# A change to a kernel

A Trainium2 kernel in Tile for eight cores. Each change is traced through the code before it is run; then its result is given, and at the end why.

## The inputs

From the reference program:

~~~python
D_MODEL = 1024
BATCH = 1
SEQ = 256
DEPTH = 1
D_MIX = D_MODEL
N_ATTN_HEADS = 8
ATTN_HEAD_DIM = 64
D_ATTN = N_ATTN_HEADS * ATTN_HEAD_DIM
D_POOL = D_MIX - D_ATTN
POOL_WINDOWS = (2, 4, 8, 16)
N_POOL_GROUPS = len(POOL_WINDOWS)
POOL_GROUP_DIM = D_POOL // N_POOL_GROUPS
D_IN = 3 * D_ATTN + D_POOL
MOBA_BLOCK = 256
MOBA_TOPK = 3
Q_CHUNK = 32
N_MEM = 256
XA_HEADS = 4
XA_HEAD_DIM = D_MODEL // XA_HEADS
D_FF = 2816
MACARON_WEIGHT = 0.5
RMS_EPS = 1e-6
kernel_name = "hybrid_moba_pool_macaron_block"
_drawn_inputs = setup_float32
def setup_float32(seed: int = 0) -> dict:
    key = jax.random.key(0)
    ks = jax.random.split(key, 24)
    def nrm(k, shape, fan_in):
        return jax.random.normal(k, shape, jnp.float32) * fan_in ** -0.5
    def gain(k, shape):
        return 1.0 + 0.1 * jax.random.normal(k, shape, jnp.float32)
    L = DEPTH
    return {
        "x": jax.random.normal(ks[0], (BATCH, SEQ, D_MODEL), jnp.float32),
        "mem": jax.random.normal(ks[1], (BATCH, N_MEM, D_MODEL), jnp.float32),
        "ffn1_pre_g": gain(ks[2], (L, D_MODEL)),
        "ffn1_w_gate": nrm(ks[3], (L, D_MODEL, D_FF), D_MODEL),
        "ffn1_w_up": nrm(ks[4], (L, D_MODEL, D_FF), D_MODEL),
        "ffn1_w_down": nrm(ks[5], (L, D_FF, D_MODEL), D_FF),
        "ffn1_post_g": gain(ks[6], (L, D_MODEL)),
        "mix_pre_g": gain(ks[7], (L, D_MODEL)),
        "w_in": nrm(ks[8], (L, D_MODEL, D_IN), D_MODEL),
        "pool_w": nrm(ks[9], (L, N_POOL_GROUPS, POOL_GROUP_DIM, POOL_GROUP_DIM), POOL_GROUP_DIM),
        "pool_scale": gain(ks[10], (L, D_POOL)),
        "w_out": nrm(ks[11], (L, D_MIX, D_MODEL), D_MIX),
        "mix_post_g": gain(ks[12], (L, D_MODEL)),
        "xa_pre_g": gain(ks[13], (L, D_MODEL)),
        "mem_g": gain(ks[14], (L, D_MODEL)),
        "xa_wq": nrm(ks[15], (L, D_MODEL, XA_HEADS * XA_HEAD_DIM), D_MODEL),
        "xa_wkv": nrm(ks[16], (L, D_MODEL, 2 * XA_HEADS * XA_HEAD_DIM), D_MODEL),
        "xa_wo": nrm(ks[17], (L, XA_HEADS * XA_HEAD_DIM, D_MODEL), XA_HEADS * XA_HEAD_DIM),
        "xa_post_g": gain(ks[18], (L, D_MODEL)),
        "ffn2_pre_g": gain(ks[19], (L, D_MODEL)),
        "ffn2_w_gate": nrm(ks[20], (L, D_MODEL, D_FF), D_MODEL),
        "ffn2_w_up": nrm(ks[21], (L, D_MODEL, D_FF), D_MODEL),
        "ffn2_w_down": nrm(ks[22], (L, D_FF, D_MODEL), D_FF),
        "ffn2_post_g": gain(ks[23], (L, D_MODEL)),
    }
def setup_float32(seed=0):
    import zlib
    import numpy as np
    out = dict(_drawn_inputs(seed))
    spreads = {}
    factors = {}
    for name, (base, spread) in spreads.items():
        noise = np.random.default_rng([zlib.crc32(name.encode()), seed]).standard_normal(out[name].shape)
        drawn = base * np.exp(spread * noise) if base else spread * noise
        out[name] = __import__('jax').numpy.asarray(drawn.astype(out[name].dtype))
    for name, factor in factors.items():
        out[name] = (out[name] * factor).astype(out[name].dtype)
    return out
def setup_inputs():
    return {k: jnp.asarray(v).astype(jnp.bfloat16) for k, v in setup_float32(0).items()}
~~~

## The kernel

This version passes the check below.

~~~python
import numpy as np
import ml_dtypes
import concourse.bass as bass
from concourse import mybir
BF = mybir.dt.bfloat16
F32 = mybir.dt.float32
ALU = mybir.AluOpType
ACT = mybir.ActivationFunctionType
AX = mybir.AxisListType
EPS = 1e-6
C8 = ("core_a", "core_b", "hbm")
C4 = ("core_a", "core_b")
FW = (128, 128, 96)
NH, TW, OW = 2, 128, 16
def input_shard_spec():
    return {
        "ffn1_w_gate": (None, None, C8),
        "ffn1_w_up": (None, None, C8),
        "ffn1_w_down": (None, C8, None),
        "ffn2_w_gate": (None, None, C8),
        "ffn2_w_up": (None, None, C8),
        "ffn2_w_down": (None, C8, None),
        "pool_w": (None, C4, None, "hbm"),
        "pool_scale": (None, C8),
        "xa_wq": (None, None, C4),
        "xa_wo": (None, C4, None),
    }
def _tables():
    s = np.arange(256)[:, None]
    t = np.arange(256)[None, :]
    pool = np.zeros((8, 256, 256), np.float32)
    for c in range(8):
        w = (2, 4, 8, 16)[c // 2]
        inside = (s <= t) & (s > t - w)
        pool[c] = np.where(inside, 1.0 / np.minimum(t + 1, w), 0.0) - (s == t)
    bias = np.zeros((8, 256, 256), np.float32)
    q, k = s, t
    for h in range(8):
        slope = 2.0 ** (-(h + 1))
        bias[h] = np.where(k <= q, -slope * (q - k), -1e30)
    return pool.astype(ml_dtypes.bfloat16), bias.astype(ml_dtypes.bfloat16)
def kernel(tc, ins, outs):
    nc = tc.nc
    V, S, T, G = nc.vector, nc.scalar, nc.tensor, nc.gpsimd
    pool_np, bias_np = _tables()
    pool_tab = nc.inline_tensor(pool_np.reshape(8 * 256, 256), name="pooltab")
    bias_tab = nc.inline_tensor(bias_np.reshape(8 * 256, 256), name="biastab")
    ident_tab = nc.inline_tensor(np.eye(128, dtype=ml_dtypes.bfloat16), name="identtab")
    pid = nc.partition_id()
    SYNC = mybir.DependencyInfo(mybir.DependencyClass.Sync, mybir.DependencyReason.DATA)
    ET = mybir.EngineType
    H = range(2)
    with (
        tc.sbuf_pool(name="w", bufs=1) as wp,
        tc.sbuf_pool(name="a", bufs=1) as ap_,
        tc.sbuf_pool(name="t", bufs=4) as tp,
        tc.psum_pool(name="ps", bufs=1) as pp,
    ):
        def bank(shape, dt=F32):
            return pp.tile(shape, dt, name="bank", tag="bank", bufs=7)
        first = {}
        def mm(tile, out, lhsT, rhs, stop):
            f = first.get(id(tile))
            i = T.matmul(out, lhsT=lhsT, rhs=rhs, start=f is None, stop=stop, skip_group_check=True)
            if f is None:
                first[id(tile)] = (i, tile)
            return i
        def rbuf(name, f, dt=BF):
            return ap_.tile([128, 8, f], dt, name=name)
        bufs = {}
        for h in H:
            for n in ("a2a0", "ag0", "a2a1", "ag2", "a2a3"):
                bufs[n, h] = rbuf(f"{n}_{h}", 128)
            bufs["ago", h] = ap_.tile([64, 8, 256], BF, name=f"ago_{h}")
            for n in ("rb1", "rb3"):
                bufs[n, h] = rbuf(f"{n}_{h}", OW, F32)
        xin = ap_.tile([128, 2, 8, 128], BF, name="xin")
        rin = ap_.tile([128, 2, 8, OW], F32, name="rin")
        for h in H:
            bufs["ag1", h] = xin[:, h]
            bufs["rb2", h] = rin[:, h]
        bufs["a2a2"] = rbuf("a2a2", 128)
        keys = list(bufs)
        def full(b):
            return b if isinstance(b, bass.AP) else b[:]
        trig = {}
        with (
            tc.collective(replica_groups=[list(range(8))], shared_outs=[full(bufs[k]) for k in keys], sems=len(keys)) as cc,
            tc.manual_schedule(engines={ET.PE, ET.DVE, ET.Activation, ET.SP, ET.Pool}),
        ):
            sem = dict(zip(keys, cc.sems))
            def send(key, src, **pattern):
                d = full(bufs[key])
                inc = cc.remote_dma_broadcast_einops(d, src, remote_sem=sem[key], **pattern)
                for i in reversed(nc.cur_bb.bb.instructions):
                    if "Hostgen" in type(i).__name__:
                        trig[key] = i
                        break
                cc.wait_inc(sem[key], inc, acquire=[d])
                return bufs[key]
            def gather(key, src):
                return send(key, src, repeat="R p f -> S p R f")
            def alltoall(key, src):
                return send(key, src, rearrange="R p S f -> S p R f")
            x_tm = wp.tile([128, 2, 1024], BF, name="x_tm")
            ident = wp.tile([128, 128], BF, name="ident")
            g1row = wp.tile([8, 128], BF, name="g1row")
            xo_tm = wp.tile([32, 1024], BF, name="xo_tm")
            S.preload_act_table_set("natural_log_exp_and_others")
            S.dma_start(out=ident[:], in_=ident_tab[:, :])
            S.dma_start(out=g1row[:], in_=ins["ffn1_pre_g"][0].rearrange("(r c) -> r c", r=8))
            xv = ins["x"][0].rearrange("(a p) d -> p a d", p=128)
            for h in H:
                nc.sync.dma_start(out=x_tm[:, h, :], in_=xv[:, h, :])
            zero = wp.tile([128, 512], BF, name="zero")
            V.memset(zero[:], 0.0)
            psrow = wp.tile([1, 128], BF, name="psrow")
            V.memset(psrow[:], 0.0)
            grow = wp.tile([64, 128], BF, name="grow")
            gnames = ["ffn1_post_g", "mix_pre_g", "mix_post_g", "xa_pre_g", "xa_post_g", "ffn2_pre_g", "ffn2_post_g", "mem_g"]
            for i, n in enumerate(gnames):
                G.dma_start(out=grow[8 * i : 8 * i + 8, :], in_=ins[n][0].rearrange("(r c) -> r c", r=8))
            G.dma_start(out=psrow[:, 64:128], in_=ins["pool_scale"][:, :])
            def ld(out, in_, after=None):
                i = nc.sync.dma_start(out=out, in_=in_)
                if after is not None:
                    tc.add_manual_dep(i.ins, after.name, SYNC, reason="pace")
                return i
            def load_gu(n, step, after=None):
                wg = wp.tile([128, 8, 352], BF, name=f"wg{n}")
                wu = wp.tile([128, 8, 352], BF, name=f"wu{n}")
                gv = ins[f"ffn{n}_w_gate"][0].rearrange("(k p) f -> p k f", p=128)
                uv = ins[f"ffn{n}_w_up"][0].rearrange("(k p) f -> p k f", p=128)
                for k in range(0, 8, step):
                    ld(wg[:, k : k + step, :], gv[:, k : k + step, :], after)
                    ld(wu[:, k : k + step, :], uv[:, k : k + step, :], after)
                return wg, wu
            def load_d(n, after=None):
                wd = wp.tile([128, 3, 1024], BF, name=f"wd{n}")
                dv = ins[f"ffn{n}_w_down"][0]
                for i, fw in enumerate(FW):
                    ld(wd[0:fw, i, :], dv[i * 128 : i * 128 + fw, :], after)
                return wd
            wg1, wu1 = load_gu(1, 2)
            wd1 = load_d(1)
            for h in H:
                S.dma_start(out=xo_tm[16 * h : 16 * h + 16, :], in_=ins["x"][0][bass.ds(pid * 16 + h * 128, 16), :])
            wi = ins["w_in"][0].rearrange("(k p) n -> p k n", p=128)
            wqk = wp.tile([128, 8, 128], BF, name="wqk")
            wvp = wp.tile([128, 8, 192], BF, name="wvp")
            ld(wqk[:, :, 0:64], wi[:, :, bass.ds(pid * 64, 64)])
            ld(wqk[:, :, 64:128], wi[:, :, bass.ds(pid * 64 + 512, 64)])
            ld(wvp[:, :, 0:64], wi[:, :, bass.ds(pid * 64 + 1024, 64)])
            ld(wvp[:, :, 64:192], wi[:, :, bass.ds((pid // 2) * 128 + 1536, 128)])
            bias = wp.tile([128, 2, 256], BF, name="bias")
            ptab = wp.tile([128, 2, 256], BF, name="ptab")
            pw = wp.tile([128, 64], BF, name="pw")
            wo1 = wp.tile([128, 1024], BF, name="wo1")
            m_tm = wp.tile([128, 2, 1024], BF, name="m_tm")
            wk_ = wp.tile([128, 8, 256], BF, name="wk_")
            wv_ = wp.tile([128, 8, 256], BF, name="wv_")
            wq = wp.tile([128, 8, 256], BF, name="wq")
            wo = wp.tile([128, 2, 1024], BF, name="wo")
            def load_tabs(after):
                ld(bias[:], bias_tab[bass.ds(pid * 256, 256), :].rearrange("(a p) t -> p a t", p=128), after)
                ld(ptab[:], pool_tab[bass.ds(pid * 256, 256), :].rearrange("(a p) t -> p a t", p=128), after)
                ld(pw[:], ins["pool_w"][0, 0], after)
            def load_wout(after):
                wov = ins["w_out"][0]
                ld(wo1[0:64, :], wov[bass.ds(pid * 64, 64), :], after)
                ld(wo1[64:128, :], wov[bass.ds(pid * 64 + 512, 64), :], after)
            def load_mem(after):
                for a in range(2):
                    ld(m_tm[:, a, :], ins["mem"][0][a * 128 : a * 128 + 128, :], after)
            def load_kv(after):
                kvv = ins["xa_wkv"][0].rearrange("(k p) n -> p k n", p=128)
                for w, off in ((wk_, 0), (wv_, 1024)):
                    for k in (0, 4):
                        ld(w[:, k : k + 4, :], kvv[:, k : k + 4, bass.ds((pid // 2) * 256 + off, 256)], after)
            def load_q(after):
                v = ins["xa_wq"][0].rearrange("(k p) n -> p k n", p=128)
                for k in (0, 4):
                    ld(wq[:, k : k + 4, :], v[:, k : k + 4, :], after)
            def load_o(after):
                for a in range(2):
                    ld(wo[:, a, :], ins["xa_wo"][0][a * 128 : a * 128 + 128, :], after)
            onesm = wp.tile([128, 128], BF, name="onesm")
            V.memset(onesm[:], 1.0 / 1024)
            ones = wp.tile([128, 128], BF, name="ones")
            V.memset(ones[:], 1.0)
            onef = wp.tile([1, 1], F32, name="onef")
            V.memset(onef[:], 1.0)
            epst = wp.tile([128, 2], F32, name="epst")
            V.memset(epst[:, 0:1], EPS)
            V.memset(epst[:, 1:2], 4 * EPS)
            wps = pp.tile([128, 512], F32, name="warm", tag="warm", bufs=1)
            def warm(n, cols=256):
                for _ in range(n):
                    T.matmul(wps[:, 0:cols], lhsT=zero[:, 0:128], rhs=zero[:, 0:cols], start=True, stop=True, skip_group_check=True)
            SETS = {"exp": "natural_log_exp_and_others", "silu": "silu_and_others"}
            tab = {"kind": "exp"}
            def use_table(kind):
                S.preload_act_table_set(SETS[kind])
                tab["kind"] = kind
            def phase(kind, i):
                assert tab["kind"] == kind
            def rsqrt(out, in_, half=False):
                l = tp.tile(list(in_.shape), F32, name="lnt")
                phase("exp", S.activation(l[:], in_, ACT.Ln, scale=4.0 if half else 1.0, bias=epst[:, 1:2] if half else epst[:, 0:1]))
                phase("exp", S.activation(out, l[:], ACT.Exp, scale=-0.5))
            warm(15)
            gps = bank([128, 8], BF)
            T.transpose(gps[:], g1row[:], ident[0:8, 0:8])
            g1 = wp.tile([128, 8], F32, name="g1")
            V.tensor_copy(out=g1[:], in_=gps[:])
            xg = ap_.tile([128, 8, 256], BF, name="xg0")
            for h in H:
                for q in range(2):
                    ps = bank([128, 4, 128], BF)
                    for k in range(4):
                        T.transpose(ps[:, k, :], x_tm[:, h, (4 * q + k) * 128 : (4 * q + k) * 128 + 128], ident[:])
                    for k in range(0, 4, 2):
                        kk = 4 * q + k
                        if h == 0 or k == 2:
                            V.tensor_tensor(xg[:, kk : kk + 2, h * 128 : h * 128 + 128], ps[:, k : k + 2, :], g1[:, kk : kk + 2].unsqueeze(2).to_broadcast([128, 2, 128]), ALU.mult)
                        else:
                            for e in range(2):
                                S.activation(xg[:, kk + e, h * 128 : h * 128 + 128], ps[:, k + e, :], ACT.Copy, scale=g1[:, kk + e : kk + e + 1])
                if h == 0:
                    warm(2)
            warm(1)
            junk = ap_.tile([128, 1024], BF, name="junk")
            dg = ap_.tile([128, 2, 128], BF, name="dg")
            for h in H:
                ss = tp.tile([128, 1], F32, name="ss0")
                S.activation(junk[:], x_tm[:, h, :], ACT.Square, scale=1.0 / 32, accum_out=ss[:])
                r0 = tp.tile([128, 1], F32, name="r0")
                rsqrt(r0[:], ss[:])
                V.tensor_scalar(dg[:, h, :], ident[:], r0[:], None, ALU.mult)
            use_table("silu")
            GI = {n: i for i, n in enumerate(gnames)}
            gt = wp.tile([128, 8, 8], F32, name="gt")
            gg = wp.tile([128, 3, 8], F32, name="gg")
            pscl = wp.tile([128, 1], F32, name="pscl")
            rb0 = ap_.tile([128, 2, 128], F32, name="rb0")
            x0 = ap_.tile([128, 2, 8, OW], F32, name="x0")
            xcur = [x0]
            def gain(n):
                return gt[:, GI[n], :].unsqueeze(2).to_broadcast([128, 8, OW])
            def setup_late():
                ps = bank([128, 256])
                T.matmul(ps[:], lhsT=ones[:], rhs=dg[:].rearrange("p h t -> p (h t)"), start=True, stop=True)
                V.tensor_copy(out=rb0[:].rearrange("p h t -> p (h t)"), in_=ps[:])
                gps = bank([128, 64], BF)
                T.transpose(gps[:], grow[:], ident[0:64, 0:64])
                V.tensor_copy(out=gt[:].rearrange("p a b -> p (a b)"), in_=gps[:])
                gps = bank([128, 1], BF)
                T.transpose(gps[:], psrow[:], ident[0:1, 0:1])
                V.tensor_copy(out=pscl[:], in_=gps[:])
                ps = bank([128, 8, 32], BF)
                for k in range(8):
                    T.transpose(ps[:, k, :], xo_tm[:, k * 128 : k * 128 + 128], ident[0:32, 0:32])
                V.tensor_copy(out=x0[:].rearrange("p h k t -> p k h t"), in_=ps[:].rearrange("p k (h t) -> p k h t", h=2))
                for i in range(3):
                    V.tensor_tensor(gg[:, i, :], gt[:, 2 * i, :], gt[:, 2 * i + 1, :], ALU.mult)
            def gate_up(accs, i, u, k, rhs, wg, wu, n):
                fw = FW[i]
                mm(accs[i], accs[i][0:fw, :, u, :], (wg, wu)[u][:, k, i * 128 : i * 128 + fw],
                   rhs if n == 128 else rhs.rearrange("p (h t) -> p h t", h=2), k == 7)
            class Hid:
                def __init__(s, n, h, acc, rb):
                    s.t = ap_.tile([128, 3, TW], BF, name=f"hid{n}_{h}")
                    s.acc, s.rb, s.gu, s.sg = acc, rb, {}, {}
                def a(s, i):
                    fw = FW[i]
                    s.gu[i] = tp.tile([128, 2, TW], BF, name="gu")
                    V.tensor_tensor(s.gu[i][0:fw], s.acc(i)[0:fw], s.rb[0:fw].unsqueeze(1).to_broadcast([fw, 2, TW]), ALU.mult)
                    s.sg[i] = tp.tile([128, TW], BF, name="sg")
                    phase("silu", S.activation(s.sg[i][0:fw], s.gu[i][0:fw, 0, :], ACT.Silu))
                def b(s, i):
                    fw = FW[i]
                    V.tensor_tensor(s.t[0:fw, i, :], s.sg[i][0:fw], s.gu[i][0:fw, 1, :], ALU.mult)
            class Part:
                def __init__(s, name, key):
                    s.key = key
                    s.t = ap_.tile([128, 8, 8, OW], BF, name=f"part{name}")
                    s.ps = [bank([128, 4, TW]) for _ in range(2)]
                def mm(s, lhs, rhs, last):
                    for k in range(8):
                        mm(s.ps[k // 4], s.ps[k // 4][:, k % 4, :], lhs(k), rhs, last)
                def evac(s, q):
                    o = s.t[:, :, 4 * q : 4 * q + 4, :].rearrange("p s k t -> p k s t")
                    i_ = s.ps[q][:].rearrange("p k (s t) -> p k s t", s=8)
                    if q:
                        V.tensor_copy(out=o, in_=i_)
                    else:
                        S.activation(o, i_, ACT.Copy)
                def send(s):
                    s.r = alltoall(s.key, s.t[:].rearrange("p s k t -> p s (k t)"))
            def down(p, hid, wd, i):
                p.mm(lambda k: wd[0 : FW[i], i, k * 128 : k * 128 + 128], hid.t[0 : FW[i], i, :], i == 2)
            def tokstat(sq):
                sp = bank([128, OW])
                for k in range(8):
                    T.matmul(sp[:], lhsT=onesm[:], rhs=sq[:, k, :], start=k == 0, stop=k == 7)
                return sp
            def bc(r):
                return r[:].unsqueeze(1).to_broadcast([128, 8, OW])
            xnext = {}
            class Post:
                def __init__(s, n, h, half, gpost, gnext):
                    s.n, s.h, s.half, s.gpost, s.gnext = n, h, half, gpost, gnext
                    s.x = xcur[n][:, h]
                    if h == 0:
                        xcur.append(ap_.tile([128, 2, 8, OW], F32, name=f"x{n + 1}"))
                    s.xn = xcur[n + 1][:, h]
                def pre(s):
                    s.xgn = tp.tile([128, 8, OW], F32, name="xgn")
                    V.tensor_tensor(s.xgn[:], s.x, gain(s.gnext), ALU.mult)
                def p1(s, d, rs=range(8)):
                    s.ps = bank([128, 8, OW])
                    for r in rs:
                        T.matmul(s.ps[:].rearrange("p k t -> p (k t)"), lhsT=ident[:], rhs=d[:, r, :], start=r == rs[0], stop=r == rs[-1])
                    s.sq = tp.tile([128, 8, OW], BF, name="sq")
                    S.activation(s.sq[:], s.ps[:], ACT.Square)
                def p2(s):
                    s.sp = tokstat(s.sq)
                    s.a = tp.tile([128, 8, OW], F32, name="pa")
                    s.rf = tp.tile([128, OW], F32, name="rf")
                    if s.gnext is not None:
                        s.an = tp.tile([128, 8, OW], F32, name="pan")
                        V.tensor_tensor(s.an[:], s.ps[:], gg[:, s.n, :].unsqueeze(2).to_broadcast([128, 8, OW]), ALU.mult)
                    V.tensor_tensor(s.a[:], s.ps[:], gain(s.gpost), ALU.mult)
                    rsqrt(s.rf[:], s.sp[:], s.half)
                def final(s):
                    V.tensor_tensor(s.a[:], s.a[:], bc(s.rf), ALU.mult)
                    xo = ap_.tile([128, 2, OW, 4], BF, name=f"xo{s.h}")
                    V.tensor_tensor(xo[:].rearrange("p e t k -> p k e t"), s.a[:].rearrange("p (k e) t -> p k e t", e=2), s.x.rearrange("p (k e) t -> p k e t", e=2), ALU.add)
                    ps = bank([64, 2, 128], BF)
                    for e in range(2):
                        T.transpose(ps[:, e, :], xo[:, e].rearrange("p t k -> p (t k)"), ident[:])
                    ot = ap_.tile([64, 256], BF, name=f"ot{s.h}")
                    V.tensor_copy(out=ot[:], in_=ps[:].rearrange("p e d -> p (e d)"))
                    s.o = gather(("ago", s.h), ot[:])
                def p3(s):
                    V.tensor_tensor(s.an[:], s.an[:], bc(s.rf), ALU.mult)
                    xgo = ap_.tile([128, OW, 8], BF, name=f"xgo{s.n}_{s.h}")
                    V.tensor_tensor(xgo[:].rearrange("p t k -> p k t"), s.an[:], s.xgn[:], ALU.add)
                    gather((f"ag{s.n}", s.h), xgo[:].rearrange("p t k -> p (t k)"))
                def p4(s):
                    V.tensor_tensor(s.a[:], s.a[:], bc(s.rf), ALU.mult)
                    V.tensor_tensor(s.xn, s.a[:], s.x, ALU.add)
                    s.sq2 = tp.tile([128, 8, OW], BF, name="sq2")
                    S.activation(s.sq2[:], s.xn, ACT.Square)
                def p5(s):
                    sp2 = tokstat(s.sq2)
                    rb = ap_.tile([128, OW], F32, name=f"rbo{s.n + 1}_{s.h}")
                    rsqrt(rb[:], sp2[:])
                    gather((f"rb{s.n + 1}", s.h), rb[:])
            def posts(n, ra, rb_, half, gpost, gnext, w, f):
                A, B = Post(n, 0, half, gpost, gnext), Post(n, 1, half, gpost, gnext)
                A.pre(); B.pre()
                A.p1(*ra); f(w[0]); A.p2(); f(w[1]); B.p1(*rb_); f(w[2]); A.p3(); B.p2(); f(w[3]); A.p4(); B.p3()
                A.p5(); f(w[4]); B.p4(); f(w[5]); B.p5()
            def gk(key):
                d = bufs[key][:].rearrange("p r (t k) -> p (r t) k", k=8)
                return lambda k: d[:, :, k]
            mT = ap_.tile([128, 8, 256], BF, name="mT")
            xkT = ap_.tile([128, 2, 256], BF, name="xkT")
            xv_ = ap_.tile([128, 2, 256], BF, name="xv_")
            rm = ap_.tile([128, 2], F32, name="rm")
            dgm = ap_.tile([128, 2, 128], BF, name="dgm")
            rmb = ap_.tile([128, 256], F32, name="rmb")
            sm = ap_.tile([128, 2], F32, name="sm")
            def mem_sq(a):
                S.activation(junk[:], m_tm[:, a, :], ACT.Square, scale=1.0 / 32, accum_out=sm[:, a : a + 1])
            def mem_r():
                rsqrt(rm[:], sm[:])
                for a in range(2):
                    V.tensor_scalar(dgm[:, a, :], ident[:], rm[:, a : a + 1], None, ALU.mult)
            def mem_rb():
                ps = bank([128, 256])
                T.matmul(ps[:], lhsT=ones[:], rhs=dgm[:].rearrange("p h t -> p (h t)"), start=True, stop=True)
                V.tensor_copy(out=rmb[:], in_=ps[:])
            def mem_T(a, q):
                ps = bank([128, 4, 128], BF)
                for k in range(4):
                    T.transpose(ps[:, k, :], m_tm[:, a, (4 * q + k) * 128 : (4 * q + k) * 128 + 128], ident[:])
                for k in range(0, 4, 2):
                    kk = 4 * q + k
                    V.tensor_tensor(mT[:, kk : kk + 2, a * 128 : a * 128 + 128], ps[:, k : k + 2, :],
                                    gt[:, GI["mem_g"], kk : kk + 2].unsqueeze(2).to_broadcast([128, 2, 128]), ALU.mult)
            def kv_steps():
                ps = bank([128, 2, 256])
                for dc in range(2):
                    for k in range(8):
                        mm(ps, ps[:, dc, :], wk_[:, k, dc * 128 : dc * 128 + 128], mT[:, k, :], k == 7)
                        if (dc, k) == (1, 7):
                            V.tensor_tensor(xkT[:], ps[:], rmb[:].unsqueeze(1).to_broadcast([128, 2, 256]), ALU.mult)
                        yield
                ps = bank([128, 2, 256])
                for mc in range(2):
                    for k in range(8):
                        mm(ps, ps[:, mc, :], mT[:, k, mc * 128 : mc * 128 + 128], wv_[:, k, :], k == 7)
                        if k == 7:
                            S.activation(xv_[:, mc, :], ps[:, mc, :], ACT.Copy, scale=rm[:, mc : mc + 1])
                        yield
            kv = kv_steps()
            def fill(n):
                for i in range(n):
                    if next(kv, 0) == 0:
                        warm(n - i)
                        break
            kT = ap_.tile([64, 256], BF, name="kT")
            vp = ap_.tile([128, 2, 192], BF, name="vp")
            mixo = [ap_.tile([128, TW], BF, name=f"mixo{h}") for h in H]
            class Mix:
                def __init__(s, h):
                    s.h = h
                    s.rhs = gk(("ag0", h))
                    s.rb = bufs["rb1", h][:].rearrange("p r t -> p (r t)")
                def qk(s):
                    h = s.h
                    aqk = bank([128, TW])
                    for k in range(8):
                        T.matmul(aqk[:], lhsT=wqk[:, k, :], rhs=s.rhs(k), start=k == 0, stop=k == 7)
                    s.qT = tp.tile([64, TW], BF, name="qT")
                    V.tensor_tensor(kT[:, h * TW : h * TW + TW], aqk[64:128, :], s.rb[64:128, :], ALU.mult)
                    V.scalar_tensor_tensor(s.qT[:], aqk[0:64, :], 0.125, s.rb[0:64, :], ALU.mult, ALU.mult)
                def vp(s):
                    h = s.h
                    avp = bank([128, 192])
                    for k in range(8):
                        T.matmul(avp[:], lhsT=s.rhs(k), rhs=wvp[:, k, :], start=k == 0, stop=k == 7)
                    rp = bank([128, 1])
                    T.matmul(rp[:], lhsT=s.rb[0:1, :], rhs=onef[:], start=True, stop=True)
                    rc = tp.tile([128, 1], F32, name="rc")
                    V.tensor_copy(out=rc[:], in_=rp[:])
                    S.activation(vp[:, h, :], avp[:], ACT.Copy, scale=rc[:])
                def score(s):
                    h, n = s.h, TW * (s.h + 1)
                    sps = bank([128, 256])
                    T.matmul(sps[:, 0:n], lhsT=s.qT[:], rhs=kT[:, 0:n], start=True, stop=True)
                    s.sc = tp.tile([128, 256], F32, name="sc")
                    V.tensor_tensor(s.sc[:, 0:n], sps[:, 0:n], bias[:, h, 0:n], ALU.add)
                    s.mx = tp.tile([128, 1], F32, name="mx")
                    V.tensor_reduce(s.mx[:], s.sc[:, 0:n], AX.X, ALU.max, negate=True)
                def soft(s):
                    n = TW * (s.h + 1)
                    ex = tp.tile([128, 256], BF, name="ex")
                    zz = tp.tile([128, 1], F32, name="zz")
                    phase("exp", S.activation(ex[:, 0:n], s.sc[:, 0:n], ACT.Exp, bias=s.mx[:], accum_out=zz[:]))
                    rz = tp.tile([128, 1], F32, name="rz")
                    V.reciprocal(rz[:], zz[:])
                    s.pr = tp.tile([128, 256], BF, name="pr")
                    V.tensor_scalar(s.pr[:, 0:n], ex[:, 0:n], rz[:], None, ALU.mult)
                def av(s):
                    h = s.h
                    ptp = bank([128, 2, 128], BF)
                    for b in range(h + 1):
                        T.transpose(ptp[:, b, :], s.pr[:, b * 128 : b * 128 + 128], ident[:])
                    pT = tp.tile([128, 2, 128], BF, name="pT")
                    V.tensor_copy(out=pT[:, 0 : h + 1, :], in_=ptp[:, 0 : h + 1, :])
                    s.pT = pT
                def o(s):
                    h = s.h
                    ops_ = bank([64, TW])
                    for b in range(h + 1):
                        T.matmul(ops_[:], lhsT=vp[:, b, 0:64], rhs=s.pT[:, b, :], start=b == 0, stop=b == h)
                    S.activation(mixo[h][0:64, :], ops_[:], ACT.Copy)
                def pool1(s):
                    h = s.h
                    dps = bank([128, TW])
                    for b in range(h + 1):
                        T.matmul(dps[:], lhsT=vp[:, b, 64:192], rhs=ptab[:, b, h * TW : h * TW + TW], start=b == 0, stop=b == h)
                    s.dT = tp.tile([128, TW], BF, name="dT")
                    S.activation(s.dT[:], dps[:], ACT.Copy)
                def pool2(s):
                    yps = bank([128, TW])
                    T.matmul(yps[64:128, :], lhsT=pw[:], rhs=s.dT[:], start=True, stop=True)
                    S.activation(mixo[s.h][64:128, :], yps[64:128, :], ACT.Copy, scale=pscl[64:128, :])
                def out(s):
                    s.p = Part(f"m{s.h}", ("a2a1", s.h))
                    s.p.mm(lambda k: wo1[:, k * 128 : k * 128 + 128], mixo[s.h][:], True)
                    s.p.evac(0)
                    s.p.evac(1)
                    s.p.send()
            def cross():
                j = pid % 2
                xh = ap_.tile([128, 128, 8], BF, name="xh")
                V.tensor_copy(out=xh[:].rearrange("p t k -> p (t k)").unsqueeze(1),
                              in_=xin[:, bass.ds(j, 1), :, :].rearrange("p j r f -> p j (r f)"))
                rh = ap_.tile([128, 128], F32, name="rh")
                aq = bank([128, 2, 128])
                for k in range(8):
                    for dc in range(2):
                        mm(aq, aq[:, dc, :], wq[:, k, dc * 128 : dc * 128 + 128], xh[:, :, k], k == 7)
                V.tensor_copy(out=rh[:].unsqueeze(1), in_=rin[:, bass.ds(j, 1), :, :].rearrange("p j r t -> p j (r t)"))
                xq = ap_.tile([128, 2, 128], BF, name="xq")
                V.scalar_tensor_tensor(xq[:], aq[:], 1.0 / 16, rh[:].unsqueeze(1).to_broadcast([128, 2, 128]), ALU.mult, ALU.mult)
                warm(2)
                sps = bank([128, 256])
                for dc in range(2):
                    T.matmul(sps[:], lhsT=xq[:, dc, :], rhs=xkT[:, dc, :], start=dc == 0, stop=dc == 1)
                mx = tp.tile([128, 1], F32, name="mx")
                V.tensor_reduce(mx[:], sps[:], AX.X, ALU.max, negate=True)
                ex = tp.tile([128, 256], BF, name="ex")
                zz = tp.tile([128, 1], F32, name="zz")
                phase("exp", S.activation(ex[:], sps[:], ACT.Exp, bias=mx[:], accum_out=zz[:]))
                rz = tp.tile([128, 1], F32, name="rz")
                V.reciprocal(rz[:], zz[:])
                pr = tp.tile([128, 256], BF, name="pr")
                V.tensor_scalar(pr[:], ex[:], rz[:], None, ALU.mult)
                warm(8)
                ptp = bank([128, 2, 128], BF)
                for b in range(2):
                    T.transpose(ptp[:, b, :], pr[:, b * 128 : b * 128 + 128], ident[:])
                pT = tp.tile([128, 2, 128], BF, name="pT")
                V.tensor_copy(out=pT[:], in_=ptp[:])
                ops_ = bank([128, 2, 128])
                for dc in range(2):
                    for mc in range(2):
                        mm(ops_, ops_[:, dc, :], xv_[:, mc, dc * 128 : dc * 128 + 128], pT[:, mc, :], mc == 1)
                oT = ap_.tile([128, 2, 128], BF, name="oT")
                S.activation(oT[:, 0], ops_[:, 0], ACT.Copy)
                V.tensor_copy(out=oT[:, 1], in_=ops_[:, 1])
                warm(1)
                p = Part("x", "a2a2")
                for i in range(2):
                    p.mm(lambda k: wo[:, i, k * 128 : k * 128 + 128], oT[:, i, :], i == 1)
                p.evac(0)
                p.evac(1)
                p.send()
                return p.r
            def store(h, o):
                nc.sync.dma_start(out=outs[0][0, h * 128 : h * 128 + 128, :].rearrange("(r t) (k d) -> (t k) r d", r=8, k=4), in_=o[:])
            load_tabs(None)
            accs = [bank([128, 2, 2, TW]) for _ in FW]
            for k in range(8):
                for i in range(3):
                    for u in range(2):
                        gate_up(accs, i, u, k, xg[:, k, :], wg1, wu1, 256)
                if k == 5:
                    setup_late()
            A, B = (Hid(1, h, (lambda i, h=h: accs[i][:, h]), rb0[:, h]) for h in H)
            A.a(0); A.a(1); A.a(2); A.b(0); A.b(1); A.b(2)
            warm(3)
            PA = Part("f1_0", ("a2a0", 0))
            for i in range(3):
                down(PA, A, wd1, i)
            B.a(0); B.a(1); B.a(2); B.b(0)
            PA.evac(0); PA.evac(1); PA.send()
            B.b(1); B.b(2)
            use_table("exp")
            PB = Part("f1_1", ("a2a0", 1))
            for i in range(3):
                down(PB, B, wd1, i)
            PB.evac(0); PB.evac(1); PB.send()
            warm(6)
            load_wout(trig["a2a0", 0])
            load_mem(trig["a2a0", 0])
            posts(0, (PA.r,), (PB.r,), True, "ffn1_post_g", "mix_pre_g", (1, 2, 2, 2, 2, 2), warm)
            mem_sq(0); mem_sq(1); mem_r()
            load_kv(trig["rb1", 1])
            load_q(trig["rb1", 1])
            load_o(trig["rb1", 1])
            wg2, wu2 = load_gu(2, 2, trig["rb1", 1])
            mem_T(0, 0); mem_T(0, 1); mem_T(1, 0)
            A, B = Mix(0), Mix(1)
            A.qk(); A.vp(); A.score(); A.pool1(); A.soft(); A.pool2()
            B.qk(); A.av(); B.vp(); B.score(); A.o(); B.pool1(); A.out(); B.soft(); B.pool2()
            mem_T(1, 1); mem_rb()
            B.av(); fill(2); B.o(); fill(2); B.out()
            wd2 = load_d(2, trig["a2a1", 1])
            fill(4)
            posts(1, (A.p.r,), (B.p.r,), False, "mix_post_g", "xa_pre_g", (2, 3, 2, 2, 3, 3), fill)
            fill(12)
            xr = cross()
            warm(10)
            A, B = (Post(2, h, False, "xa_post_g", "ffn2_pre_g") for h in H)
            A.pre(); B.pre()
            A.p1(xr, range(0, 8, 2)); B.p1(xr, range(1, 8, 2)); warm(1)
            A.p2(); B.p2(); warm(3)
            A.p3(); B.p3(); A.p4(); B.p4(); warm(3); A.p5(); B.p5()
            use_table("silu")
            warm(3)
            hs = []
            for h in H:
                rhs = gk(("ag2", h))
                acc2 = [bank([128, 1, 2, TW]) for _ in FW]
                hs.append(Hid(2, h, (lambda i, a=acc2: a[i][:, 0]), bufs["rb3", h][:].rearrange("p r t -> p (r t)")))
                for i in range(3):
                    for u in range(2):
                        for k in range(8):
                            gate_up(acc2, i, u, k, rhs(k), wg2, wu2, 128)
                    hs[h].a(i)
                    if i:
                        hs[h].b(i - 1)
                hs[h].b(2)
            P = [Part(f"f2_{h}", ("a2a3", h)) for h in H]
            for i in range(3):
                down(P[0], hs[0], wd2, i)
            P[0].evac(0); P[0].evac(1); P[0].send()
            use_table("exp")
            for i in range(3):
                down(P[1], hs[1], wd2, i)
            P[1].evac(0); P[1].evac(1); P[1].send()
            warm(5)
            A, B = (Post(3, h, True, "ffn2_post_g", None) for h in H)
            A.p1(P[0].r); warm(1); A.p2(); B.p1(P[1].r); A.final(); B.p2(); B.final()
            store(0, A.o)
            store(1, B.o)
~~~

## The check

Each version is built for the chip and then run in the instruction-level simulator with its race detector on. The run must end, and the outputs must be finite and agree with the reference within bounds. A version can fail by a data race, a semaphore race, a deadlock, NaN or inf, wrong values, a read of memory that it has not written, or a refusal by the build. The simulator fills memory that was never written with NaN and refuses most reads of bytes that still belong to an earlier tile. Tile gives a tile its slot at its first write; tiles of one tag take their slots in the order in which the code first writes them, while other ready work may be reordered; a deadlock over slots is found when the kernel is built.

## Change 1, to the kernel above

~~~diff
--- before.py
+++ after.py
@@ -145,13 +145,6 @@
             wd1 = load_d(1)
             for h in H:
                 S.dma_start(out=xo_tm[16 * h : 16 * h + 16, :], in_=ins["x"][0][bass.ds(pid * 16 + h * 128, 16), :])
-            wi = ins["w_in"][0].rearrange("(k p) n -> p k n", p=128)
-            wqk = wp.tile([128, 8, 128], BF, name="wqk")
-            wvp = wp.tile([128, 8, 192], BF, name="wvp")
-            ld(wqk[:, :, 0:64], wi[:, :, bass.ds(pid * 64, 64)])
-            ld(wqk[:, :, 64:128], wi[:, :, bass.ds(pid * 64 + 512, 64)])
-            ld(wvp[:, :, 0:64], wi[:, :, bass.ds(pid * 64 + 1024, 64)])
-            ld(wvp[:, :, 64:192], wi[:, :, bass.ds((pid // 2) * 128 + 1536, 128)])
             bias = wp.tile([128, 2, 256], BF, name="bias")
             ptab = wp.tile([128, 2, 256], BF, name="ptab")
             pw = wp.tile([128, 64], BF, name="pw")
@@ -184,6 +177,15 @@
             def load_o(after):
                 for a in range(2):
                     ld(wo[:, a, :], ins["xa_wo"][0][a * 128 : a * 128 + 128, :], after)
+            load_mem(None)
+            wi = ins["w_in"][0].rearrange("(k p) n -> p k n", p=128)
+            wqk = wp.tile([128, 8, 128], BF, name="wqk")
+            wvp = wp.tile([128, 8, 192], BF, name="wvp")
+            ld(wqk[:, :, 0:64], wi[:, :, bass.ds(pid * 64, 64)])
+            ld(wqk[:, :, 64:128], wi[:, :, bass.ds(pid * 64 + 512, 64)])
+            ld(wvp[:, :, 0:64], wi[:, :, bass.ds(pid * 64 + 1024, 64)])
+            ld(wvp[:, :, 64:192], wi[:, :, bass.ds((pid // 2) * 128 + 1536, 128)])
+            load_tabs(None)
             onesm = wp.tile([128, 128], BF, name="onesm")
             V.memset(onesm[:], 1.0 / 1024)
             ones = wp.tile([128, 128], BF, name="ones")
@@ -288,15 +290,24 @@
                 def mm(s, lhs, rhs, last):
                     for k in range(8):
                         mm(s.ps[k // 4], s.ps[k // 4][:, k % 4, :], lhs(k), rhs, last)
-                def evac(s, q):
-                    o = s.t[:, :, 4 * q : 4 * q + 4, :].rearrange("p s k t -> p k s t")
-                    i_ = s.ps[q][:].rearrange("p k (s t) -> p k s t", s=8)
-                    if q:
+                def mmq(s, lhs, rhs, n):
+                    for q in range(2):
+                        for i in range(n):
+                            for k in range(4 * q, 4 * q + 4):
+                                mm(s.ps[q], s.ps[q][:, k % 4, :], lhs(i, k), rhs(i), i == n - 1)
+                        s.evac(q, 0, 2, V)
+                        s.evac(q, 2, 4, S)
+                def evac(s, q, a=0, b=4, e=None):
+                    o = s.t[:, :, 4 * q + a : 4 * q + b, :].rearrange("p s k t -> p k s t")
+                    i_ = s.ps[q][:, a:b].rearrange("p k (s t) -> p k s t", s=8)
+                    if e is V or (e is None and q):
                         V.tensor_copy(out=o, in_=i_)
                     else:
                         S.activation(o, i_, ACT.Copy)
                 def send(s):
                     s.r = alltoall(s.key, s.t[:].rearrange("p s k t -> p s (k t)"))
+            def downq(p, hid, wd):
+                p.mmq(lambda i, k: wd[0 : FW[i], i, k * 128 : k * 128 + 128], lambda i: hid.t[0 : FW[i], i, :], 3)
             def down(p, hid, wd, i):
                 p.mm(lambda k: wd[0 : FW[i], i, k * 128 : k * 128 + 128], hid.t[0 : FW[i], i, :], i == 2)
             def tokstat(sq):
@@ -386,7 +397,11 @@
                 ps = bank([128, 4, 128], BF)
                 for k in range(4):
                     T.transpose(ps[:, k, :], m_tm[:, a, (4 * q + k) * 128 : (4 * q + k) * 128 + 128], ident[:])
-                for k in range(0, 4, 2):
+                mps[a, q] = ps
+            mps = {}
+            def mem_ev(a, q, ks=(0, 2)):
+                ps = mps[a, q]
+                for k in ks:
                     kk = 4 * q + k
                     V.tensor_tensor(mT[:, kk : kk + 2, a * 128 : a * 128 + 128], ps[:, k : k + 2, :],
                                     gt[:, GI["mem_g"], kk : kk + 2].unsqueeze(2).to_broadcast([128, 2, 128]), ALU.mult)
@@ -424,6 +439,9 @@
                     aqk = bank([128, TW])
                     for k in range(8):
                         T.matmul(aqk[:], lhsT=wqk[:, k, :], rhs=s.rhs(k), start=k == 0, stop=k == 7)
+                    s.aqk = aqk
+                def qk_ev(s):
+                    h, aqk = s.h, s.aqk
                     s.qT = tp.tile([64, TW], BF, name="qT")
                     V.tensor_tensor(kT[:, h * TW : h * TW + TW], aqk[64:128, :], s.rb[64:128, :], ALU.mult)
                     V.scalar_tensor_tensor(s.qT[:], aqk[0:64, :], 0.125, s.rb[0:64, :], ALU.mult, ALU.mult)
@@ -432,6 +450,9 @@
                     avp = bank([128, 192])
                     for k in range(8):
                         T.matmul(avp[:], lhsT=s.rhs(k), rhs=wvp[:, k, :], start=k == 0, stop=k == 7)
+                    s.avp = avp
+                def vp_ev(s):
+                    h, avp = s.h, s.avp
                     rp = bank([128, 1])
                     T.matmul(rp[:], lhsT=s.rb[0:1, :], rhs=onef[:], start=True, stop=True)
                     rc = tp.tile([128, 1], F32, name="rc")
@@ -481,9 +502,7 @@
                     S.activation(mixo[s.h][64:128, :], yps[64:128, :], ACT.Copy, scale=pscl[64:128, :])
                 def out(s):
                     s.p = Part(f"m{s.h}", ("a2a1", s.h))
-                    s.p.mm(lambda k: wo1[:, k * 128 : k * 128 + 128], mixo[s.h][:], True)
-                    s.p.evac(0)
-                    s.p.evac(1)
+                    s.p.mmq(lambda i, k: wo1[:, k * 128 : k * 128 + 128], lambda i: mixo[s.h][:], 1)
                     s.p.send()
             def cross():
                 j = pid % 2
@@ -526,15 +545,11 @@
                 V.tensor_copy(out=oT[:, 1], in_=ops_[:, 1])
                 warm(1)
                 p = Part("x", "a2a2")
-                for i in range(2):
-                    p.mm(lambda k: wo[:, i, k * 128 : k * 128 + 128], oT[:, i, :], i == 1)
-                p.evac(0)
-                p.evac(1)
+                p.mmq(lambda i, k: wo[:, i, k * 128 : k * 128 + 128], lambda i: oT[:, i, :], 2)
                 p.send()
                 return p.r
             def store(h, o):
                 nc.sync.dma_start(out=outs[0][0, h * 128 : h * 128 + 128, :].rearrange("(r t) (k d) -> (t k) r d", r=8, k=4), in_=o[:])
-            load_tabs(None)
             accs = [bank([128, 2, 2, TW]) for _ in FW]
             for k in range(8):
                 for i in range(3):
@@ -548,33 +563,44 @@
             PA = Part("f1_0", ("a2a0", 0))
             for i in range(3):
                 down(PA, A, wd1, i)
-            B.a(0); B.a(1); B.a(2); B.b(0)
+            B.a(0); B.a(1); B.a(2); B.b(0); B.b(1); B.b(2)
             PA.evac(0); PA.evac(1); PA.send()
-            B.b(1); B.b(2)
             use_table("exp")
             PB = Part("f1_1", ("a2a0", 1))
-            for i in range(3):
-                down(PB, B, wd1, i)
-            PB.evac(0); PB.evac(1); PB.send()
-            warm(6)
+            downq(PB, B, wd1)
+            PB.send()
             load_wout(trig["a2a0", 0])
-            load_mem(trig["a2a0", 0])
-            posts(0, (PA.r,), (PB.r,), True, "ffn1_post_g", "mix_pre_g", (1, 2, 2, 2, 2, 2), warm)
-            mem_sq(0); mem_sq(1); mem_r()
-            load_kv(trig["rb1", 1])
-            load_q(trig["rb1", 1])
-            load_o(trig["rb1", 1])
-            wg2, wu2 = load_gu(2, 2, trig["rb1", 1])
+            MA, MB = Mix(0), Mix(1)
+            A, B = (Post(0, h, True, "ffn1_post_g", "mix_pre_g") for h in H)
             mem_T(0, 0); mem_T(0, 1); mem_T(1, 0)
-            A, B = Mix(0), Mix(1)
-            A.qk(); A.vp(); A.score(); A.pool1(); A.soft(); A.pool2()
-            B.qk(); A.av(); B.vp(); B.score(); A.o(); B.pool1(); A.out(); B.soft(); B.pool2()
-            mem_T(1, 1); mem_rb()
-            B.av(); fill(2); B.o(); fill(2); B.out()
+            A.pre(); B.pre()
+            mem_sq(0)
+            mem_ev(0, 0)
+            warm(2)
+            A.p1(PA.r); warm(1); A.p2(); warm(2)
+            mem_ev(0, 1, (0,))
+            B.p1(PB.r); warm(2); A.p3(); B.p2(); warm(2); A.p4(); B.p3(); A.p5(); warm(1)
+            B.p4()
+            MA.qk(); B.p5(); MA.vp()
+            load_kv(trig["ag0", 1])
+            load_q(trig["ag0", 1])
+            mem_T(1, 1)
+            mem_sq(1); mem_r()
+            mem_ev(0, 1, (2,)); mem_ev(1, 0)
+            MB.qk(); MA.qk_ev(); MA.score(); MA.vp_ev(); MB.vp(); MA.soft(); MA.pool1(); MB.qk_ev(); MB.score(); MB.vp_ev(); MA.pool2()
+            MA.av(); warm(1); MA.o(); MB.pool1(); MB.soft(); MA.out(); MB.pool2()
+            load_o(trig["a2a1", 0])
+            MB.av(); fill(2); MB.o(); fill(2); MB.out()
+            mem_ev(1, 1); mem_rb()
+            wg2, wu2 = load_gu(2, 2, trig["a2a1", 1])
             wd2 = load_d(2, trig["a2a1", 1])
-            fill(4)
-            posts(1, (A.p.r,), (B.p.r,), False, "mix_post_g", "xa_pre_g", (2, 3, 2, 2, 3, 3), fill)
-            fill(12)
+            fill(2)
+            A, B = (Post(1, h, False, "mix_post_g", "xa_pre_g") for h in H)
+            A.pre(); B.pre()
+            A.p1(MA.p.r); fill(2); A.p2(); fill(3); B.p1(MB.p.r); fill(2); A.p3(); B.p2(); fill(2); A.p4(); B.p3(); A.p5(); fill(3); B.p4(); fill(2); B.p5()
+            fill(8)
+            for _ in kv:
+                pass
             xr = cross()
             warm(10)
             A, B = (Post(2, h, False, "xa_post_g", "ffn2_pre_g") for h in H)
@@ -598,13 +624,11 @@
                         hs[h].b(i - 1)
                 hs[h].b(2)
             P = [Part(f"f2_{h}", ("a2a3", h)) for h in H]
-            for i in range(3):
-                down(P[0], hs[0], wd2, i)
-            P[0].evac(0); P[0].evac(1); P[0].send()
+            downq(P[0], hs[0], wd2)
+            P[0].send()
             use_table("exp")
-            for i in range(3):
-                down(P[1], hs[1], wd2, i)
-            P[1].evac(0); P[1].evac(1); P[1].send()
+            downq(P[1], hs[1], wd2)
+            P[1].send()
             warm(5)
             A, B = (Post(3, h, True, "ffn2_post_g", None) for h in H)
             A.p1(P[0].r); warm(1); A.p2(); B.p1(P[1].r); A.final(); B.p2(); B.final()
~~~

### Trace

1. Hunks in order.
 - `wqk`/`wvp` loads move below the load helpers. `load_mem(None)` goes before them and `load_tabs(None)` after. Buffers: `m_tm`, `wqk`, `wvp`, `bias`, `ptab`, `pw`, SP queue.
 - `Part.mmq` added; `evac` gains `a, b, e`; `downq` added. Tag "bank".
 - `mem_T` split into transposes and `mem_ev`, joined by the dict `mps`.
 - `Mix.qk`/`vp` split into `qk_ev`/`vp_ev`.
 - `Mix.out`, `cross`, PB and both f2 parts use `mmq`.
 - `posts(...)` is written out and interleaved with mem and Mix work. Pacing triggers become `ag0,1`, `a2a1,0`, `a2a1,1`. Fill counts change.

2. Moved loads. `load_mem` and `load_tabs` are defined above their new calls, and `m_tm`, `bias`, `ptab`, `pw` are allocated above the helpers. With `None`, `ld` adds no dependency. The old `load_mem(trig["a2a0", 0])` and the old `load_tabs(None)` are removed, so each buffer is still loaded exactly once. The removed trigger was labelled "pace" and `m_tm` has no earlier user. Closed.

3. `mmq` arithmetic. For q=0, i runs 0..n-1 and k runs 0..3; for q=1, k runs 4..7. The target is `s.ps[q][:, k % 4, :]`, [128,128] fp32, so four of them fill one 2 KiB bank. For PB (n=3): the first matmul, (i=0,k=0), has `start=f is None` true. (0,1) to (0,3) start false on other columns whose bits were just cleared, so they overwrite. i=1 and i=2 then accumulate. The Trainium skill's PSUM page describes exactly this: the first flagged matmul clears the whole bank, and later groups on disjoint columns overwrite. q=1 has its own tile id, and `first` keeps the tile alive, so ids cannot recycle. Column groups never restart. The sums equal the old ones.

4. `evac(q,0,2,V)` then `evac(q,2,4,S)`: two engines read one bank. Can they collide? The skill says two readers in one bank and quadrant do collide. However, both reads are of the single tile `s.ps[q]`, and Tile serializes any pair of engines touching the same bank of one tensor. They write disjoint `k` slices of `s.t`: 4q..4q+1 and 4q+2..4q+3, covering 0..7 over both q. Shapes: `s.ps[q][:, 0:2]` becomes [128,2,8,16], and so does `o`. With no `e`, PA keeps its old behaviour: q=0 on S, q=1 on V. Legal and ordered.

5. PB inputs. `downq` reads all three slices of B's hid in its first q pass, so `B.b(1); B.b(2)` must come first, and they now stand before it. `use_table("exp")` falls after the last Silu, which is in `B.a(2)`. The copies that follow belong to every set.

6. `mps` banks held across PE work: can the 7 slots lock up? Suppose slots rotated strictly. Numbering from the start: five early tiles 0-4, accs 5-7, setup 8-11, PA 12-13, PB 14-15, mem 16-18, A.ps 19, A.sp 20, B.ps 21, B.sp 22, A.sp2 23, aqk 24. Tile 24 would need slot 17's tile, (0,1), which is released only by `mem_ev(0,1,(2,))`. That sits on V behind the `dgm` ops of `mem_r`, which wait for S, which waits in `B.p5` for a PE sum queued behind `MA.qk`. That would be a cycle.

7. Is the rotation premise true? The passing kernel tests it. There the first kv bank is written by `fill(2)` before `B.o()`. Then come ops, two Part banks, A.ps, A.sp, B.ps, and B.sp is the seventh after it. Steps issued by then: 2+2+4+2+3+2 = 15, so the 16th step, which precedes the kv release, is queued on PE behind B.sp. Strict rotation would lock that kernel, yet it passes. Slots therefore come from a free pool, and step 6's cycle rests on a false premise.

8. Live counts under a free pool, in code order. After the three mem_T: (0,0),(0,1),(1,0) = 3, and PB is already evacuated. `mem_ev(0,0)` drops one to 2. A.ps and A.sp reach 4 and release in `p2`; B likewise. MA.qk, B's sp2, MA.vp with (0,1),(1,0): at most 5. mem_T(1,1): (0,1),(1,0),aqk,avp,(1,1) = 5. After `mem_ev(1,0)`: 3. MB.qk 4; `qk_ev` frees aqk; score 4; rp 4; `vp_ev` frees avp. Later (1,1) plus kv plus two Part banks plus ops is at most 5. Never above 7, so no first write needs a release that stands later in the code.

9. `fill` runs before `mem_ev(1,1)`: does kv read unwritten `mT`? The two fills before `MB.out()` take steps k=0,1 then k=2,3 of dc=0, reading `mT[:, 0..3, 0:256]`. `mem_ev(0,0)` writes kk 0..3 for tokens 0:128 and `mem_ev(1,0)` writes kk 0..3 for 128:256, both earlier. k=4 comes with the `fill(2)` after `mem_ev(1,1)`; `mem_ev(0,1)` in its two parts wrote kk 4..5 and 6..7 for a=0. The margin is exactly zero steps, but it holds.

10. kv totals: 4+2+(2+3+2+2+3+2)+8 = 28 of 32; `for _ in kv` takes the last four before `cross`. `xkT` is formed at step 16, after `mem_rb` wrote `rmb`. `rm` is complete before `xv_`: `mem_sq(0)` and `mem_sq(1)` both precede `mem_r`.

11. Mix order. MA.score follows MA.qk_ev. MA.pool1 follows MA.vp_ev, which writes `vp[:,0]`. MB.score follows MB.qk_ev, so `kT` is whole. MB.pool1 follows MB.vp_ev. MA.out follows MA.o and MA.pool2, and MB.out follows MB.o and MB.pool2. `MB.soft` precedes `MB.av`. The 4-deep tags hold at most two live Mix values.

12. Cross-core order. PE waits at MA.qk for `ag0,0`, sent by every core in A.p3, which is earlier. B.p5, behind MA.qk, sends `rb1,1`, which is needed only by MB.qk_ev, later. `Mix(0)` built early only forms access patterns; the reads come after `wait_inc` in code. No cycle.

13. Triggers. `trig["ag0",1]` exists after B.p3, `a2a1,0` after MA.out, `a2a1,1` after MB.out, and each is used later. On SP, `load_wout` precedes `load_kv`, `load_o`, gu2 and wd2, so no trigger depends on a load queued behind its own waiter: MB.out needs `wo1` and `wk_`, both earlier.

14. Weighing. No fault was established. The riskiest new access is the kv reads of `mT` ahead of `mem_ev(1,1)`, closed by `MB.av(); fill(2); MB.o(); fill(2)` stopping at k=3. The held mem banks come next, closed by the count of at most 5. The forecast is that it passes.

Verdict before the run: it passes the check (chance of passing: 88 in 100).

### Result

The version passed the check.

## Why change 1 passed

A near version read memory that it had not written, or went out of bounds:

~~~text
concourse.bass_interp.WorkerFailure: Worker process crashed during simulation: 3 (exit code 1), 5 (exit code 1), 6 (exit code 1), 7 (exit code 1), 8 (exit code 1)
Worker 3 raised RuntimeError: Attempt to read data for sbuf tensor xv__283 (id: 67) accessed memory that's uninitialized
(The other workers' errors are in this exception's `raised`, and on stderr.)
~~~

From that version to this one:

~~~diff
--- before.py
+++ after.py
@@ -599,5 +599,7 @@
             A.pre(); B.pre()
             A.p1(MA.p.r); fill(2); A.p2(); fill(3); B.p1(MB.p.r); fill(2); A.p3(); B.p2(); fill(2); A.p4(); B.p3(); A.p5(); fill(3); B.p4(); fill(2); B.p5()
-            fill(10)
+            fill(8)
+            for _ in kv:
+                pass
             xr = cross()
             warm(10)
~~~

It holds because `kv_steps` is run to its end before `cross()` reads its outputs. The generator yields 32 times: 16 for `xkT`, 8 for each half of `xv_`. The half with `mc` = 1 is written only at step 32, where `k == 7` reaches `S.activation(xv_[:, mc, :], ...)`.

The fills ahead of the last one make 2+2, then 2, then 2+3+2+2+3+2 = 14, so 20 steps. The near version ended with `fill(10)`: 30 steps. Its `mc` = 0 half was written at step 24; steps 31 and 32 never ran, so `xv_[:, 1, :]` had no writer when `cross()` used `xv_[:, mc, dc * 128 : dc * 128 + 128]`. The message names `xv__283` as uninitialized, which fits; that it is the second half follows from the count.

This version runs 20+8 = 28 steps, and `for _ in kv: pass` takes the remaining four whatever the earlier counts are. In the starting kernel the surplus protected the read: its fills asked for 2+2+4+15+12 = 35 steps where there are 32.

The rule comes from the code and the check: a Python generator emits only the steps drawn from it, and a matmul like the one in `cross()` may not read unwritten memory.

On a chip. No chip run of this version is shown, and a pass in the simulator leaves that open.

The trace in hindsight. The forecast was right. Step 10 decided it: 28 of 32 steps, the last four drained by the loop; the recount agrees. Step 14 ranked another access, the early `mT` reads, as riskiest; the run of the near version shows the drain was the tight place.

Step 12 is false in "needed only by MB.qk_ev": `MB.vp_ev` also reads `s.rb`, in `lhsT=s.rb[0:1, :]`. It too stands after `B.p5`, so no cycle follows.

Step 13 is loose in "MB.out needs `wo1` and `wk_`": `wk_` is read by `kv_steps`, and `MB.out` needs it only through the fills that stand ahead of it on PE.

Step 6's cycle was withdrawn by step 7. The pass settles, for the checker, the doubts about held banks and the `mT` margin.

To carry over. When a generator's work is spread over counted filler calls and the counts change, add up the calls against its yields, and check that the last yield, with its final write, comes before the first reader of its outputs.
